# A change to a kernel

A Trainium2 kernel in Tile. Each change is traced through the code before it is run; then its result is given, and at the end why.

## The inputs

From the reference program:

~~~python
D_MODEL = 1024
BATCH = 1
SEQ = 1024
DEPTH = 1
N_MEM = 256
D_MIX = D_MODEL
RET_WIDTH = D_MIX // 2
RET_HEADS = 4
RET_HEAD_DIM = RET_WIDTH // RET_HEADS
POOL_WIDTH = D_MIX - RET_WIDTH
POOL_WINDOWS = (2, 4, 8, 16)
POOL_GROUP = POOL_WIDTH // len(POOL_WINDOWS)
IN_COLS = 4 * RET_WIDTH + POOL_WIDTH
CHUNK = 128
ROPE_BASE = 10000.0
XA_HEADS = 4
XA_HEAD_DIM = D_MODEL // XA_HEADS
D_FF = ((8 * D_MODEL // 3 + 255) // 256) * 256
CONV_WIDTH = 3
EPS = 1e-6
DEPTH_2 = 2
N_A_LAYERS = DEPTH_2 // 2
N_B_LAYERS = DEPTH_2 - N_A_LAYERS
HEAD_DIM = 128
GDN_HEADS = D_MODEL // HEAD_DIM
GDN_DK = HEAD_DIM
GDN_DV = HEAD_DIM
GDN_WIDTH = GDN_HEADS * HEAD_DIM
CONV_K = 4
CHUNK_2 = 64
FOX_HEADS = D_MODEL // HEAD_DIM
FOX_WIDTH = FOX_HEADS * HEAD_DIM
Q_BLOCK = 128
_drawn_inputs = setup_inputs
def setup_inputs(seed=0):
    out = dict(first_inputs(seed))
    for name, value in second_inputs(seed + 1).items():
        if name != "x":
            out[name + "_2"] = value
    return out
def setup_inputs(seed=0):
    import zlib
    import numpy as np
    out = dict(_drawn_inputs(seed))
    spreads = {}
    factors = {'ret_gn_g': 5.262,
     'xa_norm_g': 8.0,
     'mem_norm_g': 8.0,
     'ffn_norm_g': 3.037,
     'ffn_conv_b': 6.038,
     'kv_k_norm_2': 3.038,
     'fox_q_norm_2': 4.098}
    for name, (base, spread) in spreads.items():
        noise = np.random.default_rng([zlib.crc32(name.encode()), seed]).standard_normal(out[name].shape)
        drawn = base * np.exp(spread * noise) if base else spread * noise
        out[name] = __import__('jax').numpy.asarray(drawn.astype(out[name].dtype))
    for name, factor in factors.items():
        out[name] = (out[name] * factor).astype(out[name].dtype)
    return out
~~~

## The kernel

This version passes the check below. Parts that the changes do not touch are left out, as marked.

~~~python
import heapq
from contextlib import ExitStack, nullcontext
import numpy as np
import concourse.bass as bass
import concourse.tile as tile
from concourse import mybir
from concourse._compat import with_exitstack
F32 = mybir.dt.float32
F32R = mybir.dt.float32r
I32 = mybir.dt.int32
AF = mybir.ActivationFunctionType
ALU = mybir.AluOpType
AX = mybir.AxisListType
PSUM = bass.MemoryType.PSUM
DRAM = bass.MemoryType.DRAM
EPS = 1e-6
S = 1024
D = 1024
NKT = 8
NTB = 8
D_FF = 2816
NFF = D_FF // 128
RET_GAMMA = [1.0 - 2.0 ** (-5.0 - h) for h in range(4)]
POOL_WINDOWS = (2, 4, 8, 16)
C_ID, C_STRICT, C_TRI, C_NEG, C_END = 0, 128, 256, 384, 512
# ... lines 26 to 47 left out
P1 = {}
_o = 0
for _n, _k in (("mix_norm_g", 8), ("ret_gn_g", 4), ("pool_scale", 4), ("xa_norm_g", 8), ("mem_norm_g", 8),
               ("ffn_norm_g", 8), ("final_norm_g", 8), ("gdn_pre_norm_2", 8), ("gdn_o_norm_2", 1),
               ("gdn_post_norm_2", 8), ("kv_norm_2", 8), ("kv_k_norm_2", 1), ("fox_pre_norm_2", 8),
               ("fox_q_norm_2", 1), ("ffn_conv_b", 44)):
    P1[_n] = (_o, _k)
    _o += _k
P1_COLS = _o
POOL_ORDER = (3, 2, 1, 0)
VZ = [("v", 0), ("z", 0), ("v", 1), ("v", 2), ("v", 3), ("z", 1), ("z", 2), ("z", 3)]
# ... lines 59 to 64 stand in the diff
        b.append((name, 0, 8, c0, 128, gain))
    for ft in range(8):
        full("xa_wkv", ft * 128)
    for cg in range(4):
        for half in range(2):
            b.append(("xa_wkv", half * 512, 4, 1024 + cg * 256, 256, None))
    for h in range(4):
        for part in (2, 3, 0, 1):
            full("w_in", part * 512 + h * 128)
    for g in POOL_ORDER:
        full("w_in", 2048 + g * 128)
# ... lines 76 to 81 stand in the diff
    for i, n in DOWN:
        for ft in range(8):
            b.append(("ffn_w_down", i * 128, n, ft * 128, 128, None))
    for h in range(8):
        for part in (1, 0):
            full("gdn_w_in_2", part * 1024 + h * 128)
    for part, h in VZ + [("v", h) for h in range(4, 8)] + [("z", h) for h in range(4, 8)]:
        full("gdn_w_in_2", (2048 if part == "v" else 3072) + h * 128)
    for r0 in (0, 512):
        for cb in range(4):
            b.append(("gdn_w_out_2", r0, 4, cb * 256, 256, None))
    for ft in range(8):
        full("gdn_w_out_2", ft * 128)
    fox = {"k": ("kv_w_2", 0, "kv_norm_2"), "v": ("kv_w_2", 1024, "kv_norm_2"),
           "q": ("fox_w_in_2", 0, "fox_pre_norm_2"), "z": ("fox_w_in_2", 1024, "fox_pre_norm_2")}
    heads = [(kind, h) for h in range(8) for kind, h in [(k, h) for k in "kvq"] + [("z", z) for z in Z_IN.get(h, ())]]
    for kind, h in heads + [("z", z) for z in Z_END]:
        name, c0, gain = fox[kind]
        full(name, c0 + h * 128, gain)
# ... lines 101 to 104 left out
def _layout(given):
# ... lines 106 to 114 left out
    out["w_blocks"] = np.stack([padded(block(*x[:5])) for x in _blocks()])
# ... lines 116 to 118 left out
    for name, (o, k) in P1.items():
# ... lines 120 to 129 left out
T = dict(xw=6, nr0=2, nrm=2, gq0=10, gat0=1, gat1=3, gk1=1, gk2=7, gq=6, gq2=1, gk0=1, b0s=12, b1s=13, b0=12, b1=10,
# ... lines 131 to 135 left out
def tile_block(ctx, tc, t, out, dbg=None, stop=99):
    nc = tc.nc
    dbg = dbg or {}
    def dump(name, src, sub=None):
        if name in dbg:
            dst = dbg[name] if sub is None else sub(dbg[name])
            nc.sync.dma_start(out=dst, in_=src)
    mm = nc.tensor.matmul
    const = ctx.enter_context(tc.tile_pool(name="const", bufs=1))
    wp = ctx.enter_context(tc.tile_pool(name="wp", bufs=1))
    ab = ctx.enter_context(tc.tile_pool(name="ab", bufs=1))
    tiny = ctx.enter_context(tc.tile_pool(name="tiny", bufs=1))
    dram = ctx.enter_context(tc.tile_pool(name="dram", bufs=1, space=DRAM))
# ... lines 149 to 151 left out
    def pg(shape=(128, 512)):
        return psg.tile(list(shape), F32, tag="g", name="g")
    def pm(shape=(128, 512), dt=F32):
        return psm.tile(list(shape), dt, tag="m", name="m")
    cst = const.tile([128, C_END], F32, name="cst")
    ident = cst[:, C_ID:C_STRICT]
# ... lines 158 to 164 left out
    def prm(name, k=0, n=1):
        o = P1[name][0] + k
        return par[:, 0, o:o + n]
# ... lines 168 to 175 left out
    wnext = [0, 0]
# ... lines 177 to 179 left out
    def wload(i):
        _, _, nk, _, ncols, gain = wq[i]
        pool, bufs = (p0, 4) if i < 16 else (wp, 2)
        raw = pool.tile([128, nk, ncols], F32, tag="wraw", name="wraw", bufs=bufs)
        with tc.issue_after(wdma[i - 1].ins) if 0 < i < 20 else nullcontext():
            wdma[i] = nc.sync.dma_start(out=raw, in_=t["w_blocks"][i][:, :nk * ncols].rearrange("p (k c) -> p k c", k=nk))
        hi, lo = [wp.tile([128, nk, ncols], F32R, tag=nm, name=nm, bufs=3) for nm in ("whi", "wlo")]
# ... lines 187 to 193 left out
    def few_load(name, n, gain=None):
        raw = wp.tile([128, 8, n], F32, tag="wraw", name="fraw", bufs=2)
        nc.sync.dma_start(out=raw, in_=t[name].rearrange("p (k c) -> p k c", k=8))
        pair = wp.tile([128, 8, 2, n], F32R, tag="wpair", name="wpair")
        wsplit(pair[:, :, 0], pair[:, :, 1], raw, 8, gain)
        return pair
    def wtake(held=0):
        i = wnext[0]
        wnext[0] += 1
        wahead(i + LOOK + 1 - held)
        return wready.pop(i)
    def wahead(n):
        while wnext[1] < min(n, len(wq)) and wq[wnext[1]][0] not in held_back:
            wload(wnext[1])
            wnext[1] += 1
    def gemm_ft(consume, nk=NKT, act=None, order=None):
        whi, wlo = wtake()
        hi, lo = act or (ahi, alo)
        ps = [pg(), pg()]
        order = order or range(nk)
        for kt in order:
            for hf in range(2):
                c = slice(hf * 512, (hf + 1) * 512)
                mm(ps[hf], whi[:, kt, :], hi[kt][:, c], start=(kt == order[0]), stop=False)
                mm(ps[hf], whi[:, kt, :], lo[kt][:, c], start=False, stop=False)
            for hf in range(2):
                c = slice(hf * 512, (hf + 1) * 512)
                mm(ps[hf], wlo[:, kt, :], hi[kt][:, c], start=False, stop=(kt == order[-1]))
        for hf in range(2):
            consume(hf, ps[hf])
    def half_ft(w, hf, consume):
        whi, wlo = w
        c = slice(hf * 512, (hf + 1) * 512)
        ps = pg()
        for kt in range(8):
            mm(ps, whi[:, kt], ahi[kt][:, c], start=(kt == 0), stop=False)
            mm(ps, whi[:, kt], alo[kt][:, c], start=False, stop=False)
            mm(ps, wlo[:, kt], ahi[kt][:, c], start=False, stop=(kt == 7))
        consume(hf, ps)
    def split(hi, lo, src, scale=None):
        if scale is None:
            a = nc.scalar.copy(hi, src)
            return a, nc.vector.tensor_sub(lo, src, hi.bitcast(F32))
        a = nc.scalar.activation(out=hi, in_=src, func=AF.Copy, scale=scale)
        return a, nc.vector.scalar_tensor_tensor(out=lo, in0=src, scalar=scale, in1=hi.bitcast(F32),
                                                 op0=ALU.mult, op1=ALU.subtract)
    def rsqrt(y, ss, scale, eps):
        p, n = y.shape
        x = tiny.tile([p, n], F32, tag="rs_x", name="rs_x", bufs=4)
        a = tiny.tile([p, n], F32, tag="rs_a", name="rs_a", bufs=4)
        v = nc.vector
        v.tensor_scalar(x, ss, scale, eps, op0=ALU.mult, op1=ALU.add)
        v.tensor_scalar(y.bitcast(I32), x.bitcast(I32), -0.5, float(0x5F3759DF), op0=ALU.mult, op1=ALU.add)
        for _ in range(3):
            v.tensor_tensor(a, y, y, op=ALU.mult)
            v.scalar_tensor_tensor(out=a, in0=a, scalar=-0.5, in1=x, op0=ALU.mult, op1=ALU.mult)
            v.scalar_tensor_tensor(out=y, in0=a, scalar=1.5, in1=y, op0=ALU.add, op1=ALU.mult)
    kt_d = dram.tile([128, 8, 256], F32, name="kt_d")
    v_d = dram.tile([128, 2, 1024], F32, name="v_d")
# ... lines 253 to 258 stand in the diff
    at_d = dram.tile([8, 128, 8, 128], F32, name="at_d")
    gv_d = dram.tile([8, 128, 8, 128], F32, name="gv_d")
    gz_d = dram.tile([8, 128, S], F32, name="gz_d")
    dg_d = dram.tile([8, 8, 4, 32, 32], F32, name="dg_d")
    fk_d = dram.tile([8, S], F32, name="fk_d")
    x5_d = dram.tile([8, 128, D], F32, name="x5_d")
    c_d = dram.tile([8, S], F32, name="c_d")
    fo_d = dram.tile([8, 128, S], F32, name="fo_d")
    xs_d = dram.tile([8, 8, 4, 32, 32], F32, name="xs_d")
    xt_d = dram.tile([8, 8, 4, 32, 32], F32, name="xt_d")
    def to_rows(col, dst, pool):
        n = col.shape[-1]
        ps = pm((n, 128))
        nc.tensor.transpose(ps, col, ident)
# ... lines 273 to 275 left out
    def token_sums(acc, n=8):
        ss = tiny.tile([128, 8], F32, tag="tsum", name="tsum", bufs=3)
        for a in range(0, n, 4):
            w = min(4, n - a)
            ps = pm((128, w, 128))
            for j in range(w):
                nc.tensor.transpose(ps[:, j], acc[:, (a + j) * 128:(a + j + 1) * 128], ident)
            nc.vector.tensor_reduce(out=ss[:, a:a + w], in_=ps, axis=AX.X, op=ALU.add)
        return ss[:, :n]
    def rope_tables(pool):
        nc.sync.dma_start(out=alog, in_=t["gdn_a_log_2"].to_broadcast([128, 8]))
        nc.sync.dma_start(out=dtb, in_=t["gdn_dt_bias_2"].to_broadcast([128, 8]))
        nc.sync.dma_start(out=fb, in_=t["kv_forget_bias_2"].unsqueeze(0).to_broadcast([128, 8]))
        posi = pool.tile([128, S], I32, tag="q", name="posi", bufs=2)
        nc.sync.dma_start(out=posi, in_=t["positions"].to_broadcast([128, S]))
# ... lines 291 to 309 left out
        nc.scalar.activation(out=sinx, in_=ang, func=AF.Sin, scale=rc[:, R_SIGN:R_SIGN + 1])
        nc.scalar.activation(out=cos, in_=red, func=AF.Sin, scale=-1.0, bias=halfpi)
    rtc = ctx.enter_context(ExitStack())
    rtp = rtc.enter_context(tc.tile_pool(name="rtp", bufs=1, side="right", reuse_waits="tile"))
# ... lines 314 to 318 left out
    with tc.tile_pool(name="p0", bufs=1, reuse_waits="tile") as p0:
# ... lines 320 to 326 left out
        def squares(acc, src, first, n):
# ... lines 328 to 330 left out
            sq = p0.tile([128, n], F32, tag=f"sq{n}", name="sq", bufs=2)
            nc.scalar.activation(out=sq, in_=src, func=AF.Square)
            nc.gpsimd.tensor_tensor(acc, acc, sq, op=ALU.add)
        def load_mem(k):
            nc.sync.dma_start(out=memt[:, k:k + 2], in_=t["mem_t"][k * 128:(k + 2) * 128].rearrange("(k p) m -> p k m", p=128))
            for kt in (k, k + 1):
                last = split(mhi[:, kt], mlo[:, kt], memt[:, kt], scale=prm("mem_norm_g", kt))
# ... lines 338 to 349 left out
        def wk_ft(ft):
            whi, wlo = wtake()
# ... lines 352 to 357 left out
        def wv_cg(cg):
            ps = [pg((128, 256)), pg((128, 256))]
            for half in range(2):
                whi, wlo = wtake()
# ... lines 362 to 370 left out
        for k in range(0, 8, 2):
            last = load_mem(k)
            if k == 0:
                wahead(1)
        for ft in range(8):
# ... lines 376 to 383 left out
        nc.vector.tensor_tensor(kst, kst, rmb.unsqueeze(1).to_broadcast([128, 8, 256]), op=ALU.mult)
# ... lines 385 to 395 left out
    with tc.tile_pool(name="p1", bufs=1, reuse_waits="tile") as p1:
# ... lines 397 to 430 left out
        def retention(h, tiles):
# ... lines 432 to 450 left out
            st = p1.tile([128, 8, 128], F32, tag="vT", name="st")
# ... lines 452 to 471 left out
            ss = tiny.tile([128, 8], F32, tag="rss", name="rss", bufs=2)
            for a in range(2):
# ... lines 474 to 481 left out
                sq = p1.tile([128, 512], F32, tag="m1", name="sq", bufs=2)
# ... lines 483 to 487 left out
            for a in range(2):
# ... lines 489 to 494 left out
                v.scalar_tensor_tensor(out=yraw[h][:, c], in0=ps.rearrange("p a b -> p (a b)"),
                                       scalar=prm("ret_gn_g", h), in1=gs[:, c], op0=ALU.mult, op1=ALU.mult)
        def pool_gemm(g):
# ... lines 498 to 510 left out
            v.scalar_tensor_tensor(out=pl[:, 16:], in0=cur[:, PAD + 16:], scalar=1.0 / w, in1=u[:, PAD + 16:],
                                   op0=ALU.mult, op1=ALU.subtract)
            v.tensor_tensor(pl[:, :16], cur[:, PAD:PAD + 16], cnt, op=ALU.mult)
            v.tensor_tensor(pl[:, :16], pl[:, :16], u[:, PAD:PAD + 16], op=ALU.subtract)
            split(plhi, pllo, pl)
            return plhi, pllo
        def pool_out(g, pl):
            for hf in range(2):
# ... lines 519 to 523 left out
                nc.scalar.activation(out=yraw[4 + g][:, c], in_=ps, func=AF.Copy, scale=prm("pool_scale", g))
# ... lines 525 to 528 left out
        raw = p1.tile([128, 4, 128], F32, tag="m1", name="pwraw", bufs=2)
        nc.sync.dma_start(out=raw, in_=t["pool_w"][0].rearrange("g c d -> c g d"))
        split(pwhi, pwlo, raw)
        for g in POOL_ORDER:
            pool_out(g, pool_gemm(g))
        for kt in (0, 1, 2, 3, 7, 6, 5, 4):
            for hf in range(2):
                c = slice(hf * 512, (hf + 1) * 512)
                split(ahi[kt][:, c], alo[kt][:, c], yraw[kt][:, c])
            dump("ycat", yraw[kt], lambda d: d[kt])
    rtc.close()
    res_ctx = ctx.enter_context(ExitStack())
    res = res_ctx.enter_context(tc.tile_pool(name="res", bufs=1, reuse_waits="tile"))
    def new_acc(tag="acc", pool=None):
        return (pool or res).tile([128, S], F32, tag=tag, name=tag)
    def add_square(acc, first, src, c, sq=None):
        if sq is None:
            sq = acc[:, c] if first else res.tile([128, 512], F32, tag="sq", name="sq", bufs=2)
        nc.scalar.activation(out=sq, in_=src, func=AF.Square)
        if not first:
            nc.gpsimd.tensor_tensor(acc[:, c], acc[:, c], sq, op=ALU.add)
    def row_bcast(dst, col):
        for a in range(2):
            ps = pm((128, 4, 128))
            for j in range(4):
# ... lines 554 to 559 stand in the diff
        if acc is not None:
            add_square(acc, ft == 0, xT[ft][:, c], c, sq)
    def split_x(gain):
        for kt in range(8):
            for hf in range(2):
                c = slice(hf * 512, (hf + 1) * 512)
                last = split(ahi[kt][:, c], alo[kt][:, c], xT[kt][:, c], scale=gain[:, kt:kt + 1])
        return last
    acc = new_acc()
    xT = [res.tile([128, S], F32, tag=f"xT{i}", name=f"xT{i}") for i in range(8)]
    for ft in range(8):
        nc.sync.dma_start(out=xT[ft], in_=t["x_t"][ft * 128:(ft + 1) * 128])
        gemm_ft(lambda hf, ps: residual_add(ft, hf, ps, acc), order=(0, 1, 2, 3, 7, 6, 5, 4))
        dump("x1", xT[ft], lambda d: d[ft])
    if stop <= 1:
        return
    with tc.tile_pool(name="p3", bufs=1, reuse_waits="tile") as p3:
        for ft in range(4):
            nc.sync.dma_start(out=x1_d[ft], in_=xT[ft])
        split_x(prm("xa_norm_g", 0, 8))
        ss = token_sums(acc)
        r16 = tiny.tile([128, 8], F32, name="r16")
        rsqrt(r16, ss, 1.0 / D, EPS)
        nc.vector.tensor_scalar(r16, r16, 1.0 / 16.0, None, op0=ALU.mult)
        q, kv = {}, {}
        def xa_query(ft):
            q[ft] = [p3.tile([128, S], F32R, tag=nm, name=nm, bufs=3) for nm in ("qhi", "qlo")]
            def consume(hf, ps):
                c = slice(hf * 512, (hf + 1) * 512)
                split(q[ft][0][:, c], q[ft][1][:, c], ps)
            gemm_ft(consume)
        def xa_load(h):
            kv[h] = []
            raw = p3.tile([128, 2, 2, 256], F32, tag="phi", name="kvraw", bufs=2)
            for i, (nm, src) in enumerate((("k", kt_d[:, 2 * h:2 * h + 2]), ("v", v_d[:, :, h * 256:(h + 1) * 256]))):
                hi, lo = [p3.tile([128, 2, 256], F32R, tag=nm + o, name=nm + o, bufs=2) for o in ("hi", "lo")]
                nc.sync.dma_start(out=raw[:, i], in_=src)
                split(hi, lo, raw[:, i])
                kv[h] += [hi, lo]
        def xa_scores(h, hf):
            p = p3.tile([128, 4, 256], F32, tag="p", name="p", bufs=2)
            mx = tiny.tile([128, 4], F32, tag="mx", name="mx", bufs=2)
            sm = tiny.tile([128, 4], F32, tag="sm", name="sm", bufs=2)
            n0 = hf * 4
            khi, klo = kv[h][:2]
            for a in range(2):
# ... lines 606 to 615 left out
                nc.vector.tensor_reduce(out=mx[:, c2], in_=ps, axis=AX.X, op=ALU.max)
                nc.vector.scalar_tensor_tensor(out=mx[:, c2], in0=mx[:, c2], scalar=-1.0,
                                               in1=r16[:, n0 + a * 2:n0 + a * 2 + 2], op0=ALU.mult, op1=ALU.mult)
                for j in range(2):
                    i = a * 2 + j
                    nc.scalar.activation(out=p[:, i], in_=ps[:, j], func=AF.Exp, scale=r16[:, n0 + i:n0 + i + 1],
# ... lines 622 to 626 left out
        def xa_values(h, hf, p):
            phi, plo = [p3.tile([128, 2, 512], F32R, tag=nm, name=nm, bufs=2) for nm in ("phi", "plo")]
            for mb in range(2):
                ps = pm((128, 4, 128))
                for i in range(4):
                    nc.tensor.transpose(ps[:, i], p[:, i, mb * 128:(mb + 1) * 128], ident)
                split(phi[:, mb], plo[:, mb], ps.rearrange("p a b -> p (a b)"))
            c = slice(hf * 512, (hf + 1) * 512)
            vhi, vlo = kv[h][2:]
            for fb in range(2):
                kt = 2 * h + fb
                ps = pg()
# ... lines 639 to 643 left out
                if kt < 4:
                    nc.scalar.copy(xT[kt][:, c], ps)
                else:
                    split(ahi[kt][:, c], alo[kt][:, c], ps)
# ... lines 648 to 650 left out
        ps = {}
        for h in range(4):
# ... lines 653 to 661 left out
            elif h == 2:
# ... lines 663 to 666 left out
                for kt in range(4):
                    for hf in range(2):
                        c = slice(hf * 512, (hf + 1) * 512)
                        split(ahi[kt][:, c], alo[kt][:, c], xT[kt][:, c])
                    nc.sync.dma_start(out=xT[kt], in_=x1_d[kt])
                xa_values(2, 1, ps[2, 1])
                ps[3, 1] = xa_scores(3, 1)
                xa_values(3, 0, ps[3, 0])
                xa_values(3, 1, ps[3, 1])
        acc = new_acc()
        def xo_put(ft, hf, ps):
# ... lines 678 to 689 stand in the diff
        return
    gfp = const.tile([128, 8], F32, name="gfp")
    gf2 = const.tile([128, 8], F32, name="gf2")
    nc.vector.tensor_tensor(gf2, prm("final_norm_g", 0, 8), prm("final_norm_g", 0, 8), op=ALU.mult)
    nc.vector.tensor_tensor(gfp, prm("final_norm_g", 0, 8), prm("gdn_pre_norm_2", 0, 8), op=ALU.mult)
    v = nc.vector
    stc = ExitStack()
    stp = stc.enter_context(tc.tile_pool(name="stp", bufs=1, side="right", reuse_waits="tile"))
    op = {}
    for nm in ("B11", "B21", "T2"):
# ... lines 700 to 735 stand in the diff
                split(hi[:, 0], lo[:, 0], rv[:, 0])
            else:
                split(hi[:, 0], lo[:, 0], rg[:, 0])
                split(hi[:, 1], lo[:, 1], rv[:, 1])
# ... lines 740 to 746 stand in the diff
        nm, u, half = PROD[n]
        hi, lo = op[nm]
        whi, wlo = [x[:, half] for x in units[u, j]]
        more = {} if start else {"skip_group_check": True}
        for k in range(4):
# ... lines 752 to 796 stand in the diff
        v.scalar_tensor_tensor(out=c, in0=a[:, 1:1 + S], scalar=par[:, 1, 44 + j:45 + j], in1=c, op0=ALU.mult, op1=ALU.add)
# ... lines 798 to 861 stand in the diff
    acc, acc2 = new_acc(), new_acc("acc2", res2)
    xT = [res.tile([128, S], F32, tag=f"xT{i}", name=f"xT{i}") for i in range(8)]
    hpc = ExitStack()
    hp = hpc.enter_context(tc.tile_pool(name="hp", bufs=1, side="right", reuse_waits="tile"))
    def hidden(i, hi, lo):
        raw = hp.tile([128, S], F32, tag="hraw", name="hraw", bufs=3)
        nc.sync.dma_start(out=raw, in_=hid_d[i])
        split(hi, lo, raw)
    def down_last(ft, hf, ps):
        c = slice(hf * 512, (hf + 1) * 512)
        sq = None if ft == 0 else res.tile([128, 512], F32, tag="sq", name="sq", bufs=2)
        residual_add(ft, hf, ps, acc, sq)
        nc.sync.dma_start(out=x4_d[ft, :, c], in_=xT[ft][:, c])
        if ft == 0:
            nc.scalar.activation(out=acc2[:, c], in_=xT[0][:, c], func=AF.Square, scale=prm("final_norm_g"))
        else:
            v.scalar_tensor_tensor(out=acc2[:, c], in0=sq, scalar=gf2[:, ft:ft + 1], in1=acc2[:, c], op0=ALU.mult, op1=ALU.add)
    def six(first):
        tiles = [[hp.tile([128, S], F32R, tag=f"h{x}{k}", name=f"h{x}") for x in "hl"] for k in range(6)]
        for k, (hi, lo) in enumerate(tiles):
# ... lines 882 to 888 stand in the diff
        hidden(6 + ft, ahi[ft], alo[ft])
    g3 = six(14)
    for ft in range(8):
        gemm_ft(lambda hf, ps: residual_add(ft, hf, ps, None))
    for k in (6, 7):
        hidden(14 + k, ahi[k], alo[k])
    g3 = g3[0] + ahi[6:], g3[1] + alo[6:]
    for ft in range(8):
        gemm_ft(lambda hf, ps: down_last(ft, hf, ps), act=g3, order=(6, 7, 0, 1, 2, 3, 4, 5))
    split_x(gfp)
    hpc.close()
    for ft in range(8):
        dump("x3", xT[ft], lambda d: d[ft])
# ... lines 902 to 904 left out
    psx = ctx.enter_context(ExitStack())
    psm = psx.enter_context(tc.tile_pool(name="psm2", bufs=6, space=PSUM, reuse_waits="tile"))
    psg = psx.enter_context(tc.tile_pool(name="psg2", bufs=2, space=PSUM, reuse_waits="tile"))
# ... lines 908 to 912 left out
    def tick(limit=None):
        while side and side[0][0] <= clock[0]:
            _, k, gen = heapq.heappop(side)
            d = next(gen, None)
            if d is not None:
# ... lines 918 to 927 left out
    def gemm_half(w, hf, consume, kts, cols=None, bank=pg, po=None, part=(0, 8)):
        whi, wlo = w
        c = slice(hf * 512, (hf + 1) * 512)
        cs = cols or slice(0, 128)
        po = po or bank()
        for i, kt in list(enumerate(kts))[slice(*part)]:
            mm(po, whi[:, i, cs], ahi[kt][:, c], start=(i == 0), stop=False)
            mm(po, whi[:, i, cs], alo[kt][:, c], start=False, stop=False)
            mm(po, wlo[:, i, cs], ahi[kt][:, c], start=False, stop=(i == len(kts) - 1))
            if i % 2 == 1 and i < len(kts) - 1:
                step()
        if consume is None:
            return po
# ... lines 941 to 948 stand in the diff
            gemm_half(w, hf, put, K8, bank=bank)
    def gemm_few(w, hf, n, bank=pg):
        c = slice(hf * 512, (hf + 1) * 512)
        ps = bank()
        for kt in range(8):
            both = w[:, kt].rearrange("p a b -> p (a b)")
            if kt % 2 == 0:
                mm(ps[:2 * n], both, ahi[kt][:, c], start=(kt == 0), stop=False)
                mm(ps[:n], w[:, kt, 0], alo[kt][:, c], start=False, stop=False)
            else:
                mm(ps[:n], w[:, kt, 0], alo[kt][:, c], start=False, stop=False)
                mm(ps[:2 * n], both, ahi[kt][:, c], start=False, stop=(kt == 7))
# ... lines 961 to 963 left out
    def few_cols(dst, parts, n):
        ps = pm((128, 4, 2, n))
        for j in range(4):
            nc.tensor.transpose(ps[:, j].rearrange("p a b -> p (a b)"), parts[:, j * 128:(j + 1) * 128], ident[:2 * n, :2 * n])
# ... lines 968 to 971 left out
    p6c, r0c, atc, prep = [ctx.enter_context(ExitStack()) for _ in range(4)]
    r0 = r0c.enter_context(tc.tile_pool(name="r0", bufs=1, side="right", reuse_waits="tile"))
    p5c = ExitStack()
    p5 = p5c.enter_context(tc.tile_pool(name="p5", bufs=1, side="right", reuse_waits="tile"))
# ... lines 976 to 978 left out
    rft = tiny.tile([128, 16], F32, name="rft")
    rf, rt = rft[:, :8], rft[:, 8:]
    abT = {}
    def ab_half(hf):
        ps = gemm_few(wab, hf, 16, pm)
        abT[hf] = p5.tile([32, 512], F32, tag="abT", name="abT", bufs=2)
        nc.scalar.copy(abT[hf], ps)
        step()
    psk = [[None] * 2 for _ in range(2)]
    w = wtake()
    for hf in range(2):
        ab_half(hf)
        psk[0][hf] = gemm_half(w, hf, None, K8)
    st = p5.tile([128, 16], F32, name="st")
    abc = r0.tile([128, 8, 16], F32, name="abc")
    def norms():
        nonlocal normed
        v.tensor_scalar(st[:, :8], token_sums(acc), 1.0 / D, EPS, op0=ALU.mult, op1=ALU.add)
        s2 = token_sums(acc2)
        v.tensor_scalar(s2, s2, 1.0 / D, None, op0=ALU.mult)
        v.scalar_tensor_tensor(out=st[:, 8:], in0=st[:, :8], scalar=EPS, in1=s2, op0=ALU.mult, op1=ALU.add)
        rsqrt(rft, st, 1.0, 0.0)
        yield T["nrm"]
        few_cols(abc[:, :4], abT[0], 16)
        few_cols(abc[:, 4:], abT[1], 16)
        to_rows(rft, fk_d[0:2], p5)
        nc.sync.dma_start(out=rtb, in_=fk_d[1:2].to_broadcast([128, S]))
# ... lines 1006 to 1009 left out
    for hf in range(2):
# ... lines 1011 to 1017 left out
    pat = atc.enter_context(tc.tile_pool(name="pat", bufs=1, side="right", reuse_waits="tile"))
    p7 = prep.enter_context(tc.tile_pool(name="p7", bufs=1, side="right", reuse_waits="tile"))
# ... lines 1020 to 1025 left out
    p7.tile([128, 2, 4, 128], F32R, tag="rg", name="rg", bufs=2)
    for nm in ("e", "at"):
        p7.tile([128, 8, 128], F32, tag=nm, name=nm)
    p7.tile([128, 2, S], F32, tag="kq", name="kq", bufs=2)
    p6 = p6c.enter_context(tc.tile_pool(name="p6", bufs=1, reuse_waits="tile"))
# ... lines 1031 to 1046 left out
    def gates():
        v.tensor_tensor(abc, abc, rt.unsqueeze(2).to_broadcast([128, 8, 16]), op=ALU.mult)
        abh = abc.rearrange("p n j -> p j n")
        v.tensor_tensor(xa, abh[:, 0:8], dtb.unsqueeze(2).to_broadcast([128, 8, 8]), op=ALU.add)
        nc.scalar.activation(out=alog, in_=alog, func=AF.Exp)
        bt = gcol["beta"]
        nc.scalar.activation(out=bt, in_=abh[:, 8:16], func=AF.Exp, scale=-1.0)
        softplus(xa, xa, sp)
        v.tensor_tensor(xa, xa, alog.unsqueeze(2).to_broadcast([128, 8, 8]), op=ALU.mult)
        v.tensor_scalar(gcol["g"], xa, -1.0, None, op0=ALU.mult)
        split(ghi, glo, gcol["g"])
        v.tensor_scalar(bt, bt, 1.0, None, op0=ALU.add)
        v.reciprocal(out=bt, in_=bt)
        yield T["gat1"]
        g2 = gcol["g"].rearrange("p h n -> p (h n)")
        ps = pm((128, 2, 64))
        mm(ps[:, 0], tri, g2, start=True, stop=True)
        mm(ps[:, 1], ones, g2, start=True, stop=True)
        nc.scalar.activation(out=gcol["eg"].rearrange("p h n -> p (h n)"), in_=ps[:, 0], func=AF.Exp)
        nc.scalar.activation(out=gcol["egl"].rearrange("p h n -> p (h n)"), in_=ps[:, 1], func=AF.Exp)
        v.tensor_scalar(gcol["neg"], gcol["eg"], -1.0, None, op0=ALU.mult)
# ... lines 1068 to 1071 left out
    def conv_in(pool, bufs=2):
# ... lines 1073 to 1079 left out
    def row_sums(ss, src, dst=None):
        for a in range(2):
# ... lines 1082 to 1089 left out
            for j in range(4):
                sq = p7.tile([128, 128], F32, tag="sq", name="sq", bufs=1)
                nc.scalar.activation(out=sq, in_=ps[:, j], func=AF.Square, accum_out=ss[:, a * 4 + j:a * 4 + j + 1])
    kqs, es = {}, {}
    def gdn_k(h, a):
# ... lines 1095 to 1098 left out
        for x in range(2):
            s4 = slice(x * 4, x * 4 + 4)
            rg = p7.tile([128, 2, 4, 128], F32R, tag="rg", name="rg", bufs=2)
# ... lines 1102 to 1110 left out
        nc.gpsimd.tensor_tensor(e, e, tri.unsqueeze(1).to_broadcast([128, 8, 128]), op=ALU.mult)
# ... lines 1112 to 1131 left out
        at = p7.tile([128, 8, 128], F32, tag="at", name="at")
# ... lines 1133 to 1146 left out
    def solve_base(g4):
        A, X, T = [p7.tile([128, 32, 32], F32, tag=nm, name=nm) for nm in ("A", "X", "T")]
# ... lines 1149 to 1160 left out
    def solve_rest(h):
# ... lines 1162 to 1170 left out
        ps = pm((128, 8, 32))
# ... lines 1172 to 1177 left out
        ps = pm((128, 8, 32))
# ... lines 1179 to 1185 left out
        lo, hi = slice(0, 64), slice(64, 128)
        yield T["sr3"]
        ps = pm((128, 8, 64))
# ... lines 1189 to 1192 left out
        ps = pm((128, 8, 64))
# ... lines 1194 to 1254 left out
    def gdn_loop(g):
# ... lines 1256 to 1260 left out
            at = lp.tile([128, 4, 128], F32, tag="at", name="at", bufs=2)
# ... lines 1262 to 1273 left out
        def gates(n, o):
            zn = lp.tile([128, 4, 128], F32, tag="zn", name="zn", bufs=2)
            nc.sync.dma_start(out=zn, in_=gz_d[s4, :, n * 128:(n + 1) * 128].rearrange("h p c -> p h c"))
            return n, o, zn
# ... lines 1278 to 1292 left out
        for n in range(8):
# ... lines 1294 to 1296 left out
            W = lp.tile([128, 4, 128], F32, tag="W", name="W")
# ... lines 1298 to 1337 left out
            ss = lp.tile([128, 4], F32, tag="sso", name="sso", bufs=2)
            sq = lp.tile([128, 128], F32, tag="sq", name="sq")
# ... lines 1340 to 1355 left out
        for hf in range(2):
# ... lines 1357 to 1366 left out
    def both():
# ... lines 1368 to 1382 left out
    lp = lpc.enter_context(tc.tile_pool(name="lp", bufs=1, reuse_waits="tile"))
    pv = pvc.enter_context(tc.tile_pool(name="pv", bufs=1, side="right", reuse_waits="tile"))
# ... lines 1385 to 1395 left out
    for hf in range(2):
# ... lines 1397 to 1402 left out
    py = pyc.enter_context(tc.tile_pool(name="py", bufs=1, side="right", reuse_waits="tile"))
    yT = [py.tile([128, S], F32, tag=f"y{i}", name=f"y{i}") for i in range(8)]
    acys = [py.tile([128, 512], F32, name=f"acy{hf}") for hf in range(2)]
    def out_put(ft, add):
        def consume(hf, ps):
# ... lines 1408 to 1412 left out
            acc = acys[hf]
# ... lines 1414 to 1416 left out
            sq = py.tile([128, 512], F32, tag="sq", name="sq")
# ... lines 1418 to 1435 left out
    for ft in range(8):
# ... lines 1437 to 1443 left out
    p9 = p9c.enter_context(tc.tile_pool(name="p9", bufs=1, side="right", reuse_waits="tile"))
    def col_sums(dst, acc):
        ps = pm((128, 4, 128))
# ... lines 1447 to 1450 left out
    def post(hf, acy):
        c = slice(hf * 512, (hf + 1) * 512)
        s4 = slice(hf * 4, hf * 4 + 4)
        ss = tiny.tile([128, 4], F32, tag="ssy", name="ssy", bufs=2)
# ... lines 1455 to 1459 left out
        for ft in range(6):
# ... lines 1461 to 1464 left out
        rb = p9.tile([128, 512], F32, tag="rb", name="rb", bufs=2)
        ps = pm((128, 4, 128))
# ... lines 1467 to 1480 left out
        for ft in range(8):
# ... lines 1482 to 1498 left out
    for ft in range(8):
# ... lines 1500 to 1509 left out
    pe = pac.enter_context(tc.tile_pool(name="pe", bufs=1, reuse_waits="tile"))
# ... lines 1511 to 1514 left out
        return pool.tile(list(shape), dt, tag=tag or name, name=name or tag, **({"bufs": bufs} if bufs else {}))
# ... lines 1516 to 1522 left out
    def fox_kq(kind, h):
        raw = ft_([128, S], F32, tag="raw", name="raw", bufs=2)
        ss = ft_([128, 8], F32, tag="fss", name="fss", bufs=2)
        def stat(hf, sq):
# ... lines 1527 to 1542 left out
            hi, lo = hilo(kind, h)
# ... lines 1544 to 1550 left out
        def consume(hf, ps):
            sq = ft_([128, 512], F32, tag="sq", name="sq", bufs=3)
# ... lines 1553 to 1556 left out
    def fox_v(h):
        hi, lo = hilo("v", h)
# ... lines 1559 to 1567 left out
        def consume(hf, ps):
            raw = ft_([128, 512], F32, tag="sq", name="vraw", bufs=3)
# ... lines 1570 to 1594 left out
    def attention(h):
# ... lines 1596 to 1599 left out
        def scores(u, r):
# ... lines 1601 to 1614 left out
            for x in range(nbk):
# ... lines 1616 to 1620 left out
                full = w if x < nbk - 1 else w - 128
# ... lines 1622 to 1650 left out
        def values(u, jp):
            if jp == 0:
                po[u] = pm((128, 256))
            o = po[u]
            th, tl = pt.pop((u, jp))
            for x in range(2):
                jb = 2 * jp + x
                i0 = 128 if jb == 2 * u + 1 else 0
                bc = slice(jb * 128, (jb + 1) * 128)
                mm(o[:, i0:], vh[:, bc], th[:, x, i0:], start=(jb == 0), stop=False)
                mm(o[:, i0:], vl[:, bc], th[:, x, i0:], start=False, stop=False)
                mm(o[:, i0:], vh[:, bc], tl[:, x, i0:], start=False, stop=(jb == 2 * u + 1))
            if jp < u:
                return
            c = slice(u * 256, (u + 1) * 256)
            if h == 7:
                v.tensor_tensor(og[7][:, c], o, og[7][:, c], op=ALU.mult)
            else:
                ost = ft_([128, 256], F32, tag="ost", name="ost", bufs=2)
                v.tensor_copy(ost, o)
                nc.sync.dma_start(out=fo_d[h, :, c], in_=ost)
# ... lines 1672 to 1690 left out
        v.tensor_tensor(fc, fcol, r5.unsqueeze(2).to_broadcast([128, 8, 8]), op=ALU.mult)
        v.tensor_tensor(fc, fc, fb.unsqueeze(1).to_broadcast([128, 8, 8]), op=ALU.add)
# ... lines 1693 to 1697 left out
        ps = pm((128, 2, 64))
# ... lines 1699 to 1716 left out
        ps = gemm_few(wf, hf, 8)
# ... lines 1718 to 1723 left out
    for w, put in first:
# ... lines 1725 to 1730 left out
    pools["pa"] = pac.enter_context(tc.tile_pool(name="pa", bufs=1, reuse_waits="tile"))
    f_half(1)
    for w, put in first:
# ... lines 1734 to 1740 left out
    def fox_head(h, kinds):
        for kind in kinds:
            put = fox_v(h) if kind == "v" else fox_kq(kind, h)
# ... lines 1744 to 1746 left out
    def fox_gate(h):
        put = fox_z(h)
        w = wtake()
        for hf in range(2):
# ... lines 1751 to 1765 left out
        for hf in range(2):
# ... lines 1767 to 1770 left out
    pz = ctx.enter_context(tc.tile_pool(name="pz", bufs=1, reuse_waits="tile"))
# ... lines 1772 to 1797 left out
        (whi, wlo), k = w[kt // 4], kt % 4
# ... lines 1799 to 1838 left out
~~~

## The check

Each version is built for the chip and then run in the instruction-level simulator with its race detector on. The run must end, and the outputs must be finite and agree with the reference within bounds. A version can fail by a data race, a semaphore race, a deadlock, NaN or inf, wrong values, a read of memory that it has not written, or a refusal by the build. The simulator fills memory that was never written with NaN and refuses most reads of bytes that still belong to an earlier tile. Tile gives a tile its slot at its first write; tiles of one tag take their slots in the order in which the code first writes them, while other ready work may be reordered; a deadlock over slots is found when the kernel is built. The race detector takes semaphore waits and drains, with what follows from them, as order. Queue order serves between TensorE's matmuls and transposes, except in the row-tile case below; on another engine it does not order a compute instruction's write after an earlier compute instruction's read, whatever the distance. It also counts as data races, when nothing orders them, two engines on one PSUM bank and 32-partition quadrant, reads included; two matmuls from different row tiles of one tiling mode into one bank and quadrant; and two Pool instructions in which different Q7 cores both read or both write the same 16 partitions, the cores being counted from each operand's start partition. A wait on an engine's compute instruction covers its earlier compute instructions. Most reads of SBUF or PSUM bytes last written under another tensor's name are refused, padding included.

## Change 1, to the kernel above

~~~diff
--- before.py
+++ after.py
@@ -59,6 +59,7 @@
 Z_IN = {2: (0,), 3: (1,), 4: (2,), 5: (3,)}
 Z_END = (4, 7, 5, 6)
 DOWN = ((0, 6), (6, 8), (14, 8))
+AHEAD = 4
 def _blocks():
     b = []
     def full(name, c0, gain=None):
@@ -76,6 +77,8 @@
     for name in ("w_out", "xa_wq", "xa_wo"):
         for ft in range(8):
             full(name, ft * 128)
+    for ft in range(4, 8):
+        full("xa_wo", ft * 128)
     for i in range(NFF):
         full("ffn_w_up", i * 128)
         full("ffn_w_up", D_FF + i * 128)
@@ -253,6 +256,7 @@
     x1_d = dram.tile([4, 128, S], F32, name="x1_d")
     x2_d = dram.tile([8, 128, S], F32, name="x2_d")
     hid_d = dram.tile([NFF, 128, S], F32, name="hid_d")
+    up_d = dram.tile([AHEAD, 128, 2, 512], F32, name="up_d")
     x4_d = dram.tile([8, 128, S], F32, name="x4_d")
     kq_d = dram.tile([8, 128, 8, 2, 128], F32, name="kq_d")
     kn_d = dram.tile([8, 128, 8, 128], F32, name="kn_d")
@@ -554,6 +558,19 @@
                 n = a * 4 + j
                 mm(ps[:, j], col[:, n:n + 1].to_broadcast([128, 128]), ident, start=True, stop=True)
             nc.scalar.copy(dst[:, a * 512:(a + 1) * 512], ps.rearrange("p a b -> p (a b)"))
+    def norm_stat(acc, hf):
+        ss = tiny.tile([128, 4], F32, tag="hss", name="hss", bufs=2)
+        r = tiny.tile([128, 4], F32, tag="hr", name="hr", bufs=2)
+        ps = pm((128, 4, 128))
+        for j in range(4):
+            nc.tensor.transpose(ps[:, j], acc[:, hf * 512 + j * 128:hf * 512 + (j + 1) * 128], ident)
+        nc.vector.tensor_reduce(out=ss, in_=ps, axis=AX.X, op=ALU.add)
+        rsqrt(r, ss, 1.0 / D, EPS)
+        yield
+        ps = pm((128, 4, 128))
+        for j in range(4):
+            mm(ps[:, j], r[:, j:j + 1].to_broadcast([128, 128]), ident, start=True, stop=True)
+        yield ps.rearrange("p a b -> p (a b)")
     def residual_add(ft, hf, ps, acc, sq=None):
         c = slice(hf * 512, (hf + 1) * 512)
         nc.vector.tensor_tensor(xT[ft][:, c], ps, xT[ft][:, c], op=ALU.add)
@@ -678,12 +695,17 @@
             residual_add(ft, hf, ps, acc)
             c = slice(hf * 512, (hf + 1) * 512)
             nc.sync.dma_start(out=x2_d[ft, :, c], in_=xT[ft][:, c])
-        for ft in range(6):
+        mano = ctx.enter_context(ExitStack())
+        mano.enter_context(tc.manual_schedule(engines={mybir.EngineType.PE}))
+        for ft in range(4):
             gemm_ft(lambda hf, ps: xo_put(ft, hf, ps))
-        w67 = [wtake(), wtake(1)]
-        for hf in range(2):
-            for ft in (6, 7):
-                half_ft(w67[ft - 6], hf, lambda hf, ps: xo_put(ft, hf, ps))
+        for ft in range(4, 8):
+            half_ft(wtake(), 0, lambda hf, ps: xo_put(ft, hf, ps))
+        stat = norm_stat(acc, 0)
+        for ft in range(4, 8):
+            half_ft(wtake(), 1, lambda hf, ps: xo_put(ft, hf, ps))
+            if ft < 6:
+                rps = next(stat)
         for ft in range(8):
             dump("x2", xT[ft], lambda d: d[ft])
     if stop <= 2:
@@ -700,36 +722,41 @@
         op[nm] = [stp.tile([128, 4, 512], F32R, name=nm + x) for x in "hl"]
     for i, nm in enumerate(("T1", "T3", "B22", "T4")):
         op[nm] = [x[:, 2 * i:2 * i + 2].rearrange("p a (b c) -> p (a b) c", b=2) for x in (ahi_t, alo_t)]
-    rb = stp.tile([128, S], F32, name="rb")
-    raws, units = {}, {}
+    raws, units, ups = {}, {}, {}
     first_up = next(i for i, x in enumerate(wq) if x[0] == "ffn_w_up")
     assert wnext == [first_up, first_up]
+    h0, h1 = slice(0, 512), slice(512, 1024)
+    def two():
+        return stp.tile([128, 2, 512], F32, tag="two", name="two")
+    def up_raw(n, pool, tag):
+        raw = pool.tile([128, 2, 4, 128], F32, tag=tag, name="r" + tag, bufs=2)
+        nc.sync.dma_start(out=raw, in_=t["w_blocks"][n].rearrange("p (h k c) -> p h k c", h=2, k=4))
+        return raw
     def up_load(j):
-        if j >= NFF:
-            return
-        i = first_up + 2 * j
-        rg = wp.tile([128, 2, 4, 128], F32, tag="wraw", name="rg", bufs=2)
-        rv = stp.tile([128, 2, 4, 128], F32, tag="rv", name="rv", bufs=2)
-        for raw, n in ((rg, i), (rv, i + 1)):
-            nc.sync.dma_start(out=raw, in_=t["w_blocks"][n].rearrange("p (h k c) -> p h k c", h=2, k=4))
+        rg, rv = up_raw(first_up + 2 * j, wp, "wraw"), up_raw(first_up + 2 * j + 1, stp, "rv")
         sm = stp.tile([128, 2, 4, 128], F32, tag="sm", name="sm")
         g = nc.gpsimd
         g.tensor_tensor(sm[:, 1], rv[:, 0], rv[:, 1], op=ALU.add)
         g.tensor_tensor(rv[:, 0], rg[:, 0], rv[:, 0], op=ALU.subtract)
         g.tensor_tensor(sm[:, 0], rv[:, 1], rv[:, 0], op=ALU.subtract)
         raws[j] = rg, rv, sm
-    UNITS = []
-    for j in range(NFF):
-        UNITS += [(0, j), (1, j)] + ([(3, j - 1)] if j else []) + [(2, j)]
+    UNITS = [(0, j) for j in range(AHEAD)] + [(u, j) for u in (1, 2, 3) for j in (0, 1)]
+    for j in range(2, AHEAD):
+        UNITS += [(1, j)] + ([(3, j - 1)] if j > 2 else []) + [(2, j)]
+    for j in range(AHEAD, NFF):
+        UNITS += [(0, j), (1, j), (3, j - 1), (2, j)]
     UNITS.append((3, NFF - 1))
     made = [0]
-    def up_make(n):
+    def up_make(n=1):
         for u, j in UNITS[made[0]:made[0] + n]:
             made[0] += 1
-            if u == 0:
+            hi, lo = units[u, j] = [wp.tile([128, 2, 4, 128], F32R, tag=nm, name=nm, bufs=3) for nm in ("whi", "wlo")]
+            if u == 0 and j < AHEAD:
+                split(hi, lo, up_raw(first_up + 2 * j, wp, "wraw"))
+                continue
+            if j not in raws:
                 up_load(j)
             rg, rv, sm = raws[j]
-            hi, lo = [wp.tile([128, 2, 4, 128], F32R, tag=nm, name=nm, bufs=3) for nm in ("whi", "wlo")]
             if u < 2:
                 split(hi, lo, (rg, sm)[u])
             elif u == 2:
@@ -740,7 +767,6 @@
                 del raws[j]
             if u == 1:
                 nc.gpsimd.tensor_tensor(rg[:, 0], rg[:, 1], sm[:, 0], op=ALU.subtract)
-            units[u, j] = hi, lo
     PROD = {1: ("B11", 0, 0), 2: ("B21", 0, 1), 3: ("B22", 3, 0), 4: ("T4", 3, 1), 5: ("T1", 1, 1), 6: ("T2", 1, 0),
             7: ("T3", 2, 0)}
     def product(ps, n, j, start):
@@ -752,45 +778,51 @@
             mm(ps, whi[:, k], hi[:, k], start=(start and k == 0), stop=False, **more)
             mm(ps, whi[:, k], lo[:, k], start=False, stop=False, **more)
             mm(ps, wlo[:, k], hi[:, k], start=False, stop=(k == 3), **more)
-    def norm_half(hf):
-        c = slice(hf * 512, (hf + 1) * 512)
-        ss = tiny.tile([128, 4], F32, tag="hss", name="hss", bufs=2)
-        r = tiny.tile([128, 4], F32, tag="hr", name="hr", bufs=2)
-        ps = pm((128, 4, 128))
-        for j in range(4):
-            nc.tensor.transpose(ps[:, j], acc[:, hf * 512 + j * 128:hf * 512 + (j + 1) * 128], ident)
-        v.tensor_reduce(out=ss, in_=ps, axis=AX.X, op=ALU.add)
-        rsqrt(r, ss, 1.0 / D, EPS)
-        ps = pm((128, 4, 128))
-        for j in range(4):
-            mm(ps[:, j], r[:, j:j + 1].to_broadcast([128, 128]), ident, start=True, stop=True)
-        nc.scalar.copy(rb[:, c], ps.rearrange("p a b -> p (a b)"))
-        for k in range(8):
-            v.scalar_tensor_tensor(out=xT[k][:, c], in0=xT[k][:, c], scalar=prm("ffn_norm_g", k), in1=rb[:, c],
-                                   op0=ALU.mult, op1=ALU.mult)
-            if hf == 0:
-                hi, lo = op["B11" if k < 4 else "B21"]
-                split(hi[:, k % 4], lo[:, k % 4], xT[k][:, c])
-    def token_blocks():
-        h0, h1 = slice(0, 512), slice(512, 1024)
-        for k in range(4):
-            b11, b12, b21, b22 = xT[k][:, h0], xT[k][:, h1], xT[k + 4][:, h0], xT[k + 4][:, h1]
-            t3 = res.tile([128, 512], F32, tag="sq", name="t3", bufs=2)
-            v.tensor_tensor(t3, b22, b12, op=ALU.subtract)
-            v.tensor_tensor(b12, b12, b11, op=ALU.subtract)
-            v.tensor_tensor(b11, b11, t3, op=ALU.add)
-            nc.gpsimd.tensor_tensor(b21, b21, b11, op=ALU.subtract)
-            for nm, x in (("T2", b11), ("T1", b12), ("T3", t3), ("B22", b22), ("T4", b21)):
-                hi, lo = op[nm]
-                split(hi[:, k], lo[:, k], x)
-    norm_half(0)
+    def put(nm, k, x):
+        split(op[nm][0][:, k], op[nm][1][:, k], x)
+    rb = two()[:, 0]
+    nc.scalar.copy(rb, rps)
+    for k in range(8):
+        v.scalar_tensor_tensor(out=xT[k][:, h0], in0=xT[k][:, h0], scalar=prm("ffn_norm_g", k), in1=rb, op0=ALU.mult, op1=ALU.mult)
+        put("B11" if k < 4 else "B21", k % 4, xT[k][:, h0])
+    for k in range(4):
+        nc.scalar.activation(out=xT[k][:, h1], in_=xT[k][:, h1], func=AF.Copy, scale=prm("ffn_norm_g", k))
+        v.scalar_tensor_tensor(out=xT[k][:, h1], in0=xT[k + 4][:, h1], scalar=prm("ffn_norm_g", k + 4), in1=xT[k][:, h1],
+                               op0=ALU.mult, op1=ALU.subtract)
     up_make(3)
-    norm_half(1)
-    token_blocks()
+    stat = norm_stat(acc, 1)
+    for j in range(AHEAD):
+        X, y, st = pg(), pg(), two()
+        product(X, 1, j, True)
+        nc.scalar.copy(st[:, 0], X)
+        product(y, 2, j, True)
+        v.tensor_tensor(st[:, 1], y, st[:, 0], op=ALU.add)
+        nc.sync.dma_start(out=up_d[j], in_=st)
+        up_make()
+        if j < 2:
+            rps = next(stat)
+    rb = acc[:, h0]
+    nc.scalar.copy(rb, rps)
+    for k in range(4):
+        v.tensor_tensor(xT[k][:, h1], xT[k][:, h1], rb, op=ALU.mult)
+        v.tensor_tensor(xT[k][:, h0], xT[k][:, h1], xT[k][:, h0], op=ALU.add)
+        put("T2", k, xT[k][:, h0])
+    for k in range(4):
+        put("T3", k, xT[k][:, h1])
+    for k in range(4):
+        b22 = xT[k + 4][:, h1]
+        v.scalar_tensor_tensor(out=b22, in0=b22, scalar=prm("ffn_norm_g", k + 4), in1=rb, op0=ALU.mult, op1=ALU.mult)
+        t1 = res.tile([128, 512], F32, tag="sq", name="t1", bufs=2)
+        v.tensor_tensor(t1, b22, xT[k][:, h0], op=ALU.subtract)
+        put("T1", k, t1)
+    for k in range(4):
+        put("B22", k, xT[k + 4][:, h1])
+        nc.gpsimd.tensor_tensor(xT[k + 4][:, h0], xT[k + 4][:, h0], xT[k][:, h0], op=ALU.subtract)
+    for k in range(4):
+        put("T4", k, xT[k + 4][:, h0])
     res_ctx.close()
     p4c = ExitStack()
     p4 = p4c.enter_context(tc.tile_pool(name="p4", bufs=1, reuse_waits="tile"))
-    ups = {}
     def conv(j, a):
         c = p4.tile([128, S], F32, tag="c", name="c", bufs=3)
         nc.scalar.activation(out=c, in_=a[:, 2:], func=AF.Identity, scale=par[:, 2, j:j + 1], bias=prm("ffn_conv_b", j))
@@ -798,64 +830,117 @@
         v.scalar_tensor_tensor(out=c, in0=a[:, 0:S], scalar=par[:, 1, j:j + 1], in1=c, op0=ALU.mult, op1=ALU.add)
         return c
     def new_a():
-        a = p4.tile([128, 2 + S], F32, tag="a", name="a", bufs=3)
+        a = p4.tile([128, 2 + S], F32, tag="a", name="a", bufs=4)
         nc.gpsimd.memset(a[:, :2], 0.0)
         return a
-    def keep(ps, nm, bufs):
+    def keep(nm, bufs, ps, more=None):
         x = p4.tile([128, 512], F32, tag=nm, name=nm, bufs=bufs)
-        nc.scalar.copy(x, ps)
+        if more is None:
+            nc.scalar.copy(x, ps)
+        else:
+            v.tensor_tensor(x, ps, more, op=ALU.add)
         return x
-    def up_first(j):
-        X = pg()
-        product(X, 1, j, True)
-        P1 = keep(X, "P1", 1)
+    def gates(j):
+        u = ups[j]
+        u["g"] = g = conv(j, u["ag"])
+        nc.scalar.activation(out=g, in_=g, func=AF.Silu)
+    def values(j):
+        u = ups.pop(j)
+        c = conv(NFF + j, u["av"])
+        v.tensor_tensor(u["g"], u["g"], c, op=ALU.mult)
+        nc.sync.dma_start(out=hid_d[j], in_=u["g"])
+    def p12(j):
+        u = ups[j] = {"X": pg(), "ag": new_a()}
+        product(u["X"], 1, j, True)
+        P1 = keep("P1", 1, u["X"])
         y = pg()
         product(y, 2, j, True)
-        ag = new_a()
-        v.tensor_tensor(ag[:, 2:514], y, P1, op=ALU.add)
-        ups[j] = [X, ag]
-    def up_pair(j):
-        last = ups.get(j - 1)
+        v.tensor_tensor(u["ag"][:, 2:514], y, P1, op=ALU.add)
+    def p6(j, U2=None):
+        if j >= AHEAD:
+            u = ups[j]
+            product(u["X"], 6, j, False)
+            u["U2"] = keep("U2", 2, u["X"])
+            return
+        u = ups[j] = {}
+        if U2 is None:
+            U2 = p4.tile([128, 512], F32, tag="P1", name="P1")
+            nc.sync.dma_start(out=U2, in_=up_d[j, :, 0])
+        ps = pg()
+        product(ps, 6, j, True)
+        u["U2"] = U2
+        v.tensor_tensor(U2, ps, U2, op=ALU.add)
+    def p5(j):
+        u = ups[j]
+        if j < AHEAD:
+            u["X"] = pg()
+        product(u["X"], 5, j, j < AHEAD)
+        u["W"] = keep("W", 2, u["X"], u["U2"] if j < AHEAD else None)
+    def p7(j):
+        u = ups[j]
+        u["Y"] = pm()
+        product(u["Y"], 7, j, True)
+    def c22(j):
+        u = ups[j]
+        u["av"] = new_a()
+        v.tensor_tensor(u["av"][:, 514:], u["Y"], u["W"], op=ALU.add)
+    def p3(j):
+        u = ups[j]
+        product(u["X"], 3, j, False)
+        if j < AHEAD:
+            u["ag"] = new_a()
+            nc.sync.dma_start(out=u["ag"][:, 2:514], in_=up_d[j, :, 1])
+            v.tensor_tensor(u["ag"][:, 514:], u["X"], u["U2"], op=ALU.add)
+        else:
+            nc.scalar.copy(u["ag"][:, 514:], u["X"])
+        gates(j)
+    def p4_(j):
+        u = ups[j]
+        product(u["Y"], 4, j, False)
+        v.tensor_tensor(u["av"][:, 2:514], u["Y"], u["U2"], op=ALU.add)
+        values(j)
+    both = two()
+    for j in range(2):
+        nc.sync.dma_start(out=both[:, j], in_=up_d[j, :, 0])
+    for j in range(2):
+        p6(j, both[:, j])
+    for j in range(2):
+        p7(j)
+        up_make()
+    for j in range(2):
+        p5(j)
+        c22(j)
+        up_make()
+    for j in range(2):
+        p3(j)
+    for j in range(2):
+        p4_(j)
+        up_make()
+    for j in range(2, NFF + 1):
+        if AHEAD <= j < NFF:
+            p12(j)
+            up_make()
         if j < NFF:
-            X, ag = ups[j]
-            product(X, 6, j, False)
-            U2 = keep(X, "U2", 2)
-        up_make(1)
-        if last:
-            product(last[0], 3, j - 1, False)
-            nc.scalar.copy(last[1][:, 514:], last[0])
-            last[1] = g = conv(j - 1, last[1])
-            nc.scalar.activation(out=g, in_=g, func=AF.Silu)
+            p6(j)
+            up_make()
+        if j > 2:
+            p3(j - 1)
         if j < NFF:
-            product(X, 5, j, False)
-            W = keep(X, "W", 2)
-        if last:
-            up_make(1)
-            X1, g, Y, U1, av = last
-            product(Y, 4, j - 1, False)
-            v.tensor_tensor(av[:, 2:514], Y, U1, op=ALU.add)
-            u = conv(NFF + j - 1, av)
-            v.tensor_tensor(g, g, u, op=ALU.mult)
-            nc.sync.dma_start(out=hid_d[j - 1], in_=g)
-            del ups[j - 1]
+            p5(j)
+        if j > 2:
+            p4_(j - 1)
+            up_make()
         if j < NFF:
-            Y = pm()
-            product(Y, 7, j, True)
-            av = new_a()
-            v.tensor_tensor(av[:, 514:], Y, W, op=ALU.add)
-            ups[j] = [X, ag, Y, U2, av]
-            up_make(1)
-    for j in range(NFF + 1):
-        if j < NFF:
-            up_first(j)
-            up_make(1)
-        up_pair(j)
+            p7(j)
+            c22(j)
+            up_make()
     assert made[0] == len(UNITS)
     p4c.close()
     stc.close()
     for i in range(first_up, first_up + 2 * NFF):
         wdma[i] = wdma[first_up - 1]
     wnext[:] = [first_up + 2 * NFF] * 2
+    wahead(wnext[0] + 3)
     res_ctx = ctx.enter_context(ExitStack())
     res = res_ctx.enter_context(tc.tile_pool(name="res", bufs=1, reuse_waits="tile"))
     res2 = res_ctx.enter_context(tc.tile_pool(name="res2", bufs=1, reuse_waits="tile"))
@@ -882,7 +967,6 @@
             hidden(first + k, hi, lo)
         return [x[0] for x in tiles], [x[1] for x in tiles]
     g1 = six(0)
-    wahead(wnext[0] + 2)
     for ft in range(8):
         nc.sync.dma_start(out=xT[ft], in_=x2_d[ft])
         gemm_ft(lambda hf, ps: residual_add(ft, hf, ps, None), nk=6, act=g1)
@@ -941,8 +1025,6 @@
         consume(hf, po)
         step()
     K8 = list(range(8))
-    mano = ctx.enter_context(ExitStack())
-    mano.enter_context(tc.manual_schedule(engines={mybir.EngineType.PE}))
     def gemm_full(put, bank=pg):
         w = wtake()
         for hf in range(2):
~~~

### Trace

1. Hunks in order.
 - `AHEAD = 4`.
 - `_blocks` gains four blocks, `xa_wo` ft 4 to 7 a second time.
 - New DRAM tile `up_d` [4,128,2,512].
 - `norm_stat`: a generator using tiny tags `hss`, `hr` and two `pm` banks.
 - xa_wo tail: `manual_schedule` for PE is entered here. ft 0..3 run whole, ft 4..7 run as two halves, and `stat` is interleaved.
 - Weight units: `two()` (tag "two", stp, one slot), `up_raw`, and a new `UNITS` order over `whi`/`wlo` (3 slots), `wraw` (2), `rv` (2), `sm` (1).
 - Operand forming rewritten: `put`, B11/B21 first, then P1 and P1 + P2 of j = 0..3 stored to `up_d`, then T2, T3, T1, B22, T4.
 - Main loop rewritten as `p12`, `p6`, `p5`, `p7`, `c22`, `p3`, `p4_` over p4 tags P1, U2, W, a, c and PSUM `pg`/`pm`.
 - `wahead(wnext[0] + 2)` becomes `wahead(wnext[0] + 3)` and moves earlier; the later `manual_schedule` entry is removed.

2. Blocks. The tail takes ft 0..3, then 4..7, then 4..7 again: 12 takes. The list has 8 + 4 = 12 `xa_wo` blocks in that order. The old assert `wnext == [first_up, first_up]` relied on the look-ahead stopping at the held-back names, and `first_up` is searched for, so it moves with the list. Closed by `first_up = next(i for i, x in enumerate(wq) if x[0] == "ffn_w_up")`.

3. `norm_stat`. At ft = 4 the first `next` issues transposes of `acc` columns 0..511. All eight hf = 0 squares are already in the code by then (ft 0..3 whole, ft 4..7 half 0). At ft = 5 the second `next` returns the broadcast. The later `stat` over h1 is advanced at j = 0 and j = 1. `rb = acc[:, h0]` overwrites only h0, whose transposes come earlier and whose order Tile tracks. Closed.

4. Are the operands right? `xT[k][:, h1]` becomes g·x for k < 4, then g·x[k+4] minus that; times `rb` this is B22 − B12 = T3. Adding B11 gives T2. B22 − T2 = B12 − B11 = T1. B21 − T2 is T4 with a plus sign on P4. The five match the removed `token_blocks`. T1, T3, B22 and T4 sit in `ahi_t`/`alo_t`, whose readers (xa_wo) come earlier in the code. Closed.

5. Are the sums right? For j < 4: U2 = P1 + P6, W = P5 + U2, X after `p3` is P5 + P3 and U2 is added, and av's second half is P7 + W. Its first half is P7 + P4 + U2. For j >= 4, X carries P1, P6, P5, P3 as before. Values agree.

6. Units. Indices: 0..3 = (0,0..3), 4 = (1,0), 5 = (1,1), 6 = (2,0), 7 = (2,1), 8 = (3,0), 9 = (3,1), 10 = (1,2), 11 = (2,2), 12 = (1,3), 13 = (3,2), 14 = (2,3), 15 = (0,4).
 After the four ahead trips 4, 5 and 6 are live. `p7(0)` frees 6 before 4 is finished, and unit 7 is wanted by `p7(1)` before `p5(0)`. A fixed rotation would stick here, but slots come from a free pool, so 7 takes 6's slot. Then 8 takes 7's, 9 takes 4's and 10 takes 5's.
 Trip j = 2: 13 waits for `p5(2)` and 14 for `p7(2)`. Trip j = 3: 15, 16, 17 follow the releases of 12, 13, 14. From j = 4 release order equals allocation order. The total is 4+6+2+3+72+1 = 88 units; the calls offer more and the slice clips them. Closed.

7. `raws`. `up_load(2)` at index 10 needs `rg`/`rv` of j = 0, last used at index 8. `up_load(3)` at 12 needs those of j = 1, last used at 9. `up_load(4)` at 15 needs those of j = 2, last used at 13. Closed.

8. Tag "two", one slot. `rb` is read by eight products, then `st` is written; each later `st` waits for the DMA of the one before. Both halves of `st` are written before `up_d[j]` is stored, and all four `up_d[j]` are stored before they are read. This is slow but not cyclic.

9. Tag "P1", pool p4, `bufs=1`. Users: `U2 = p4.tile([128, 512], F32, tag="P1", name="P1")` for j = 2 and 3 (no `bufs`, so the pool's 1), and `keep("P1", 1, u["X"])` for j >= 4. Previously P1 lived only from its copy to the C11 add. Now U2(2) and U2(3) live until `v.tensor_tensor(u["av"][:, 2:514], u["Y"], u["U2"], op=ALU.add)` in `p4_`. Does that outlive the next allocation?

10. Trip j = 3. `p6(3)` wants the slot while U2(2) is needed by `p3(2)` and `p4_(2)`, both later in the code. The matmuls of `p6(3)` go to a fresh `ps` and do not need U2(3); only the DVE add does. PE proceeds through products 3(2), 5(3) and 4(2). X(3) can take X(2)'s bank even if `pg` had only two. The add in `p4_(2)` then frees the slot and the DMA of U2(3) runs. DVE work may be reordered around the waiting add. No cycle.

11. Trip j = 4. `p12(4)` runs `product(u["X"], 1, j, True)`, then `P1 = keep("P1", 1, u["X"])`. That copy is P1(4)'s first write and needs U2(3)'s slot. U2(3)'s last reader is the add in `p4_(3)`, which needs `product(u["Y"], 4, j, False)` for j = 3. In code order that product stands after `p12(4)`, `p6(4)`, `p3(3)` and `p5(4)`.
 `p6(4)` now has j >= AHEAD and runs `product(u["X"], 6, j, False)` on the same X(4). It accumulates over what the P1(4) copy must read, so it must wait for that copy.

12. Can PE go round it? `mano.enter_context(tc.manual_schedule(engines={mybir.EngineType.PE}))` is entered before the xa_wo loop on a stack owned by `ctx`, and nothing printed between there and this loop closes it. Its name and use mean that PE issues in code order. PE therefore stops at product 6(4), waiting for the ScalarE copy. The copy waits for the slot, the slot waits for the DVE add of `p4_(3)`, and that add waits for product 4(3), queued on PE behind product 6(4). The cycle closes. The removed version entered manual order only much later, and its P1 was freed before product 6.

13. Could the slot be freed otherwise? U2(3) is the object in `ups[3]["U2"]`, and no copy is made. First writes within a tag keep code order, and `bufs` is 1 in both calls. Nothing releases it earlier.

14. Remaining places. Tag `a` with four slots: av0, av1, ag0, ag1 come first, and the next waits for a conv already in the code; this closes. `p5`/`p3` reads of X are tracked by Tile. The space change (`a` one buffer more, 4,104 bytes before padding; stp's `rb` replaced by `two` at the same 4,096 bytes) cannot be totalled, since other pool lines are left out.

15. Weighing. Sums, operands and units hold up. The one-slot "P1" cycle at j = 4 does not depend on timing, provided PE keeps code order. The build's slot allocation should find it before anything runs. The remaining doubt is how strict `manual_schedule` is. Forecast: a deadlock over the P1 slot.

Verdict before the run: it deadlocks (chance of passing: 8 in 100).

### Result

The version deadlocked.

~~~text
DeadlockException: Deadlock detected!
Tile P1_5739 (needed by I-5740, InstTensorCopy from kernel.py::839) is waiting for a slot of tag 'P1' (without tag= or offset=, a tile's tag is its name) of pool 'p4' (bufs=1); all of that tag's slots are held by P1_5614.
Tile a_5867 (needed by I-5868, InstMemset from kernel.py::834) is waiting for a slot of tag 'a' (without tag= or offset=, a tile's tag is its name) of pool 'p4' (bufs=4); all of that tag's slots are held by a_5715, a_5725, a_5797, a_5857.
Tile rwraw_5917 (needed by I-5918, InstDMACopy from kernel.py::733) is waiting for a slot of tag 'wraw' of pool 'wp' (bufs=2); all of that tag's slots are held by rwraw_5632, rwraw_5775.
Tile rrv_5919 (needed by I-5920, InstDMACopy from kernel.py::733) is waiting for a slot of tag 'rv' of pool 'stp' (bufs=2); all of that tag's slots are held by rrv_5634, rrv_5777.
Tile whi_5773 (needed by I-5783, InstTensorCopy from kernel.py::238) is waiting for a slot of tag 'whi' (without tag= or offset=, a tile's tag is its name) of pool 'wp' (bufs=3); all of that tag's slots are held by whi_5697, whi_5718, whi_5755.
If the tiles on a line above must be live at the same time, raise bufs= for their tag or give some of them another tag.
  line 1917, in kernel: with tile.TileContext(nc, schedule_with_timeline_sim=True) as tc:
~~~

## Trying a fix

Steps 11 and 12 found it: P1_5739, the copy in `keep("P1", 1, u["X"])` for j = 4, waits for P1_5614, U2(3). U2(3) needs storage outside "P1" until `p4_(3)`; tag "U2" has two slots, idle before trip 4, and costs no space.

~~~diff
--- before.py
+++ after.py
@@ -865,5 +865,5 @@
         u = ups[j] = {}
         if U2 is None:
-            U2 = p4.tile([128, 512], F32, tag="P1", name="P1")
+            U2 = p4.tile([128, 512], F32, tag="U2", name="U2", bufs=2)
             nc.sync.dma_start(out=U2, in_=up_d[j, :, 0])
         ps = pg()
~~~

P1(4) now finds its slot empty. U2(4) takes the slot of U2(2), freed by `p4_(2)` in trip 3, and U2(5) that of U2(3), freed in trip 4, before `p6(5)`. The waits on `a`, `whi`, `wraw` and `rv` close in code order once product 6(4) runs. The tag keeps its size. The doubts are left-out pool space with the fourth `a`, and early manual order through the down projection. Chance of passing: 82 in 100.

The patched version passed the check.

The patched version passed, so the slot wait is gone and the forecast's doubts, left-out pool space and early manual order, did not come true in the check. The patched version was not run on a chip. The patch cures the fault for the check. It keeps the change whole, adds no storage, and gives up no overlap that the printed code shows. The printed lines show no second place to mend.

## Why change 1 failed

The rule that decides the case comes from the message: a tile waits while every slot of its tag is held. Before the change each U2 came from `U2 = keep(X, "U2", 2)`, on a tag of its own, and the one slot of "P1" served only the short-lived copy, whose last reader, the add into `ag[:, 2:514]`, needed only product 2.

On a chip. The build stops while the instructions are being ordered, so no program exists and nothing reaches a chip.

The trace in hindsight. The forecast of a deadlock was right, and step 11 decides it. Recounts hold: 88 units (4 + 6 + 2 + 3 + 72 + 1), 12 takes, 4,104 bytes before padding for `a`.

The result agrees with step 10: trip j = 3 gets through, since the waiting tile is needed by a TensorCopy, while U2(3) is first written by a DMA. The message does not state that PE keeps code order. Step 12 inferred that from the printed `manual_schedule` line, and the doubt in step 15 is answered only by the outcome. Step 14's space question rested on left-out lines; the patched version passed with the fourth `a` in place.

To carry over. When a tile with a longer life is given the tag of a short-lived one, check the tag's next first write against the holder's last reader in code order, above all where one engine is held to code order and a matmul between them waits on that write.
